# A change to a kernel

A Trainium2 kernel in raw Bass. Each change is traced through the code before it is run; then its result is given, and at the end why.

## The inputs

From the reference program:

~~~python
D_MODEL = 2048
BATCH = 1
SEQ = 256
DEPTH = 2
EPS = 1e-6
LRU_HEADS = 12
LRU_HEAD_DIM = 128
LRU_WIDTH = LRU_HEADS * LRU_HEAD_DIM
CONV_WIDTH = 4
LRU_C = 8.0
DIL_PATTERNS = ((128, 1), (512, 4), (2048, 16))
N_DIL = 3
ATT_HEADS_PER_GROUP = 4
ATT_HEAD_DIM = 128
ATT_HEADS = N_DIL * ATT_HEADS_PER_GROUP
ATT_WIDTH = ATT_HEADS * ATT_HEAD_DIM
ATT_OUT = ATT_HEADS_PER_GROUP * ATT_HEAD_DIM
EVEN_SIZES = (LRU_WIDTH, LRU_WIDTH, ATT_WIDTH, ATT_WIDTH, ATT_WIDTH, ATT_OUT)
EVEN_IN = 2 * LRU_WIDTH + 3 * ATT_WIDTH + ATT_OUT
EVEN_OUT = LRU_WIDTH + ATT_OUT
GLA_HEADS = 4
GLA_DK = 128
GLA_DV = 256
GLA_KW = GLA_HEADS * GLA_DK
GLA_VW = GLA_HEADS * GLA_DV
GLA_RANK = 16
GLA_TAU = 16.0
GLA_CHUNK = 64
SG_GROUPS = 4
SG_GROUP_DIM = 256
SG_WIDTH = SG_GROUPS * SG_GROUP_DIM
SG_CHUNK = 128
ODD_SIZES = (GLA_KW, GLA_KW, GLA_VW, GLA_RANK, GLA_VW, SG_WIDTH, SG_WIDTH, SG_WIDTH)
ODD_IN = 2 * GLA_KW + 2 * GLA_VW + GLA_RANK + 3 * SG_WIDTH
ODD_OUT = GLA_VW + SG_WIDTH
def setup_inputs(seed=0):
    out = dict(first_inputs(seed))
    for name, value in second_inputs(seed + 1).items():
        if name != "x":
            out[name + "_2"] = value
    return out
def setup_inputs(seed=0):
    import zlib
    import numpy as np
    out = dict(_drawn_inputs(seed))
    spreads = {}
    factors = {'hgrn_norm_g_2': 8.0, 'gdn_norm_g_2': 8.0, 'nsa_cmp_pos_2': 6.089}
    for name, (base, spread) in spreads.items():
        noise = np.random.default_rng([zlib.crc32(name.encode()), seed]).standard_normal(out[name].shape)
        drawn = base * np.exp(spread * noise) if base else spread * noise
        out[name] = __import__('jax').numpy.asarray(drawn.astype(out[name].dtype))
    for name, factor in factors.items():
        out[name] = (out[name] * factor).astype(out[name].dtype)
    return out
~~~

## The kernel

This version passes the check below. Parts that the changes do not touch are left out, as marked.

~~~python
from contextlib import ExitStack
import numpy as np
import concourse.bass as bass
from concourse import mybir
F32 = mybir.dt.float32
F32R = mybir.dt.float32r
I32 = mybir.dt.int32
ALU = mybir.AluOpType
ACT = mybir.ActivationFunctionType
AX = mybir.AxisListType
MUL, ADD, SUB, MAX, MIN = ALU.mult, ALU.add, ALU.subtract, ALU.max, ALU.min
D = 2048
EPS = 1e-6
SQ = 128.0 ** -0.5
NRAW = 3
NSPLIT = 5
R1 = ((1, 2), (1, 1), (1, 1))
R4 = ((7, 5), (3, 2))
R3 = ((5, 3), (7, 4), (3, 2), (1, 1), (3, 2), (2, 3))
TILE = 2048
HALF = 1024
# ... lines 22 to 27 stand in the diff
C_EPS = C_LEV + 7 * 128
C_HALF = C_EPS + 1
C_N = C_HALF + 8
COLS = [("ev_conv_w", 48), ("ev_conv_b", 12), ("ev_b_a", 12), ("ev_b_i", 12), ("ev_lam", 12),
        ("od_norm", 16), ("od_b_alpha", 4), ("od_b_s", 4), ("norm00", 16), ("norm02", 16), ("norm10", 16),
        ("norm12", 16), ("gdn_conv", 96), ("lb", 8), ("a_log", 8), ("dt_bias", 8), ("pos0", 32), ("pos1", 32),
        ("final_norm", 16)]
# ... lines 35 to 42 left out
M_G = [0, 384, 768]
M_C = 1152
M_CMP = 1536
M_VAL = M_CMP + 32
M_N = M_VAL + 32
SLOPE = [[2.0 ** (-8.0 * (g + 3 * j + 1) / 12) for j in range(4)] for g in range(3)]
SLOPE2 = [2.0 ** (-8.0 * (h + 1) / 16) for h in range(16)]
# ... lines 50 to 56 stand in the diff
    parts.append(np.full((128, 1), EPS))
    parts.append(np.full((128, 8), -0.5))
# ... lines 59 to 65 stand in the diff
            ok = (d >= 0) & (d <= most) & (d % dil == 0)
            out.append(np.where(ok, d, big))
# ... lines 68 to 74 stand in the diff
    return ap.to_broadcast(shape)
def inst(ap, i):
    return ap[:, i * 128:(i + 1) * 128]
def halves(ap):
    return ap.rearrange("p (c n) -> p c n", c=2)
def by_tile(ap):
# ... lines 81 to 130 left out
class Blank:
    def op(self, *args, **kw):
        return self
    activation = tensor_tensor = tensor_scalar = scalar_tensor_tensor = tensor_copy = reciprocal = op
# ... lines 135 to 138 left out
class Memory:
    def __init__(self, nc, ctx, a):
        self.nc, self.ctx, self.a = nc, ctx, a
        sb = self.sb
        self.raw = [sb(f"raw{i}", [128, TILE])[:, :] for i in range(NRAW)]
# ... lines 144 to 148 left out
        self.cst = sb("cst", [128, whole(C_N)])
# ... lines 150 to 154 left out
        self.ident = self.cst[:, C_ID:C_ID + 128]
        self.tri = self.cst[:, C_TRI:C_TRI + 128]
        self.gain = self.cst[:, C_GAIN:C_GAIN + 16]
        self.one = self.cst[:, C_ONE:C_ONE + 128]
# ... lines 159 to 162 left out
        for i, (name, ti, off, w, total) in enumerate(self.pieces):
            n += off == 0
            self.tile_of.append(n - 1)
            if off + w == total:
                self.last_piece.append(i)
# ... lines 168 to 175 left out
    def lev(self, level):
        return self.cst[:, C_LEV + level * 128:C_LEV + (level + 1) * 128]
    def cell(self, n, *key):
        if key not in self.cells:
            self.cells[key] = self.st_n
            self.st_n += n
            assert self.st_n <= 768
        at = self.cells[key]
        return self.st[:, at:at + n]
# ... lines 185 to 261 left out
    def layer4(self, own):
        sb = lambda n, s: self.sb("l4" + n, s, F32, own)
        self.l4_q = sb("q", [128, 16, 256])
# ... lines 265 to 269 left out
        self.l4_dm = sb("dm", [128, 512])[:, 0:448]
# ... lines 271 to 275 left out
        big = sb("big", [128, 8320])
# ... lines 277 to 294 left out
    def wait_ge(self, *event):
        if event not in self.k.value:
            assert not self.k.counted, event
            return
        name, n = self.k.value[event]
        if self.seen.get(name, 0) < n:
            self.seen[name] = n
            self.e.wait_ge(self.k.sem(name), n)
    def up(self, name, *key, frees=()):
        self.last = self.k.add(name, 1, key)
        for b in frees:
            self.k.value["free", b.i, b.n] = self.last
        return self.k.sem(self.last[0]), 1
# ... lines 308 to 372 left out
class Sync(Lane):
    def tiles(self, t0, t1):
        m = self.m
        for i, (name, ti, off, w, total) in enumerate(m.pieces):
# ... lines 377 to 382 left out
            self.e.dma_start(m.raw[t % NRAW][:, 0:total], src).then_inc(*self.landed(f"raw{t % NRAW}", t))
    def program(self):
# ... lines 385 to 387 left out
        def part(n, c0, c1):
            parts = [("x_pair", i) for i in range(c0 // 256, c1 // 256)]
            parts += [("x_in", nb, tt) for nb in range(c0 // 512, c1 // 512) for tt in range(2)]
            e.dma_start(m.x[:, :, c0:c1], xv[:, :, c0:c1]).then_inc(*self.landed(f"x_in{n}", also=parts))
        e.dma_start(m.cst[:, 0:C_TRI], m.a["cst"][:, 0:C_TRI]).then_inc(*self.landed("ident_in"))
        part(0, 0, 256)
        def quarter(i, sem):
            cut = slice(i * 512, i * 512 + 512)
            e.dma_start(m.raw[0][:, cut], m.a[name][ti][:, cut]).then_inc(*sem)
        def half(i, sem):
            cut = slice(i * HALF, i * HALF + HALF)
            e.dma_start(m.raw[1][:, cut], m.a[name][1][:, cut]).then_inc(*sem)
# ... lines 400 to 410 left out
        e.dma_start(m.cst[:, C_TRI:C_N], m.a["cst"][:, C_TRI:C_N]).then_inc(*self.landed("const_in"))
# ... lines 412 to 418 left out
class Pool(Lane):
    def rsqrt(self, n, *key):
        m = self.m
        self.wait_ge("var", *key)
        self.e.tensor_tensor(m.cell(n, "rs", *key), m.cell(n, "var", *key), m.cst[:, C_HALF:C_HALF + n],
                             ALU.pow).then_inc(*self.up("rstd", *key))
# ... lines 425 to 457 left out
        for nb in nbs:
# ... lines 459 to 463 left out
    def inverse_masks(self, H):
        m = self.m
        for level in range(1, 7):
# ... lines 467 to 470 left out
            self.e.tensor_tensor(heads(m.l3_dt[:, 0:512]), heads(m.l3_mx[:, 512:1024]),
                                 bc(m.lev(level).unsqueeze(1), [128, 4, 128]), MUL).then_inc(*self.up("gd_mask", H, level))
# ... lines 473 to 517 left out
class Scalar(Lane):
    def split(self, i):
# ... lines 520 to 524 left out
        else:
            self.wait_ge(f"raw{t % NRAW}", t)
# ... lines 527 to 529 left out
        self.e.activation(m.hi[i % NSPLIT][:, 0:w], m.raw[t % NRAW][:, off:off + w], ACT.Copy).then_inc(*self.up("hi", i))
    def split_half(self, i, half):
# ... lines 532 to 534 left out
        self.e.activation(m.hi[i][:, at], m.raw[0][:, of], ACT.Copy).then_inc(
            *(self.up("hi", i) if half else self.up("hi_half", i)))
    def square(self, norm, tt, nb, src, *event):
# ... lines 538 to 544 left out
        self.e.activation(m.sq[:, :], src, ACT.Square, accum_out=acc).then_inc(*self.up("square", norm, tt, nb))
        self.sq_written = ("square", norm, tt, nb)
    def x_hi(self, norm, i, gain):
# ... lines 548 to 550 left out
        for j in range(2):
            c = 2 * i + j
            self.e.activation(m.xhi[:, c, :], b.t[:, j * 256:(j + 1) * 256], ACT.Copy, scale=gain(c)).then_inc(
# ... lines 554 to 558 left out
        gain = lambda c: self.m.gain[:, c:c + 1]
# ... lines 560 to 562 left out
        for nb in range(4):
# ... lines 564 to 568 left out
        gain = lambda c: self.m.c("od_norm", c)
# ... lines 570 to 580 left out
        gain = lambda c: self.m.cell(16, "gain_x2")[:, c:c + 1]
# ... lines 582 to 598 left out
        gain = lambda c: self.m.c(name, c)
# ... lines 600 to 604 left out
        for nb in range(4):
# ... lines 606 to 609 left out
    def x_hi2(self, norm, i, tt, name):
# ... lines 611 to 613 left out
        for j in range(2):
            c = 2 * i + j
            self.e.activation(m.xhi[:, c, tt * 128:(tt + 1) * 128], b.t[:, j * 128:(j + 1) * 128], ACT.Copy,
                              scale=m.c(name, c)).then_inc(*self.up("xhi", norm, c, tt))
    def boundary(self, tag, part, nbs, src, root, norm=None, name=None):
# ... lines 619 to 621 left out
        for nb in nbs:
# ... lines 623 to 629 left out
        for nb in nbs:
# ... lines 631 to 650 left out
    def evict(self, out, tag, nb, q, scale=None, func=ACT.Copy):
# ... lines 652 to 658 left out
        for nb in range(2 if held else 4):
# ... lines 660 to 713 left out
    def layer1(self):
        m, e = self.m, self.e
        gain = lambda c: m.gain[:, c:c + 1]
# ... lines 717 to 728 left out
        for nb in range(3):
# ... lines 730 to 736 left out
        e.activation(s1, s1, ACT.Exp, scale=-1.0).then_inc(*self.up("lam_exp"))
        self.wait_ge("lam_exp")
        e.activation(s1, s1, ACT.Ln, bias=1.0).then_inc(*self.up("lam_ln"))
# ... lines 740 to 743 left out
        for nb in range(3):
            self.proj(4)
            for tt in range(2):
                self.wait_ge("l1_gate", 11)
                self.wait_ge("rstd", "x0")
# ... lines 749 to 751 left out
        for nb in range(6):
# ... lines 753 to 762 left out
    def sigmoids(self, n, src, tag):
        m = self.m
        for nb in range(n):
            self.proj(4)
            for q in range(2):
                k = nb * 4 + q * 2
                self.wait_ge("scaled", tag, nb, q)
# ... lines 770 to 773 left out
    def lru(self):
# ... lines 775 to 777 left out
        for now in skew(12, 3):
            for s, ch in now:
                if s == 2:
                    self.wait_ge("l1_gate", ch)
                    b = self.bank("l1_gate", ch)
                    e.activation(R[:, ch, :], b.t[:, 0:256], ACT.Sigmoid, bias=m.c("ev_b_a", ch)).then_inc(
                        *self.up("l1_r", ch))
                    e.activation(I[:, ch, :], b.t[:, 256:512], ACT.Sigmoid, bias=m.c("ev_b_i", ch)).then_inc(
# ... lines 786 to 788 left out
                    e.activation(TH[:, ch, 0:256], R[:, ch, :], ACT.Tanh, scale=c8[:, ch:ch + 1]).then_inc(
# ... lines 790 to 793 left out
        for g in range(3):
# ... lines 795 to 799 left out
            e.activation(m4, th, ACT.Ln, scale=-1.0, bias=1.0).then_inc(*self.up("l1_ln", g, 0))
            for ch in range(4 * g, 4 * g + 4):
                e.activation(R[:, ch, :], R[:, ch, :], ACT.Exp, scale=c8[:, ch:ch + 1]).then_inc(*self.up("l1_a", ch))
# ... lines 803 to 809 left out
            e.activation(th, th, ACT.Exp, scale=0.5).then_inc(*self.up("l1_root", g))
# ... lines 811 to 819 left out
    def attention1(self):
        m, e = self.m, self.e
        for t in range(8 * 2 + 5):
            if t >= 6 and t % 2 == 0 and (t - 6) // 2 < 8:
                it = (t - 6) // 2
                j, qt = it // 2, it % 2
# ... lines 826 to 841 left out
            if t >= 1 and t % 2 == 1 and (t - 1) // 2 < 8:
# ... lines 843 to 845 left out
                self.wait_ge("l1_soft", it, "neg")
                e.activation(s, s, ACT.Exp, bias=m.cell(1, "l1_neg", it), accum_out=m.cell(1, "l1_den", it)).then_inc(
# ... lines 848 to 851 left out
        for nb in range(2):
# ... lines 853 to 873 left out
    def tokens(self, tag, dst, last=False):
        for nb in range(2):
# ... lines 876 to 879 left out
            self.wait_ge("rstd", "x1")
# ... lines 881 to 883 left out
    def gla_attention(self):
# ... lines 885 to 887 left out
        for n in range(3):
            self.wait_ge("gla_diff", n)
            if n == 0:
                e.activation(x1, x0, ACT.Exp, scale=-1.0).then_inc(*self.up("da_exp", "gla", "k"))
            x = x2 if n == 1 else x0
            e.activation(x, x, ACT.Exp).then_inc(*self.up("da_exp", "gla", n))
# ... lines 894 to 906 left out
    def gla(self):
# ... lines 908 to 913 left out
        e.activation(ab, ab, ACT.Exp, scale=-1.0).then_inc(*self.up("gla_exp"))
        self.wait_ge("gla_exp")
        e.activation(ab, ab, ACT.Ln, bias=1.0).then_inc(*self.up("gla_ln"))
# ... lines 917 to 958 left out
    def layer3(self):
# ... lines 960 to 962 left out
        e.activation(e1, e1, ACT.Exp).then_inc(*self.up("lb_exp"))
# ... lines 964 to 1015 left out
    def block_tokens(self, dst, tag, nb, z=None):
# ... lines 1017 to 1025 left out
    def conv(self, H, parts=(0, 1, 2)):
        m, e = self.m, self.e
        for part in parts:
            dst = m.l3_qk[:, 4 * part:4 * part + 4, :] if part < 2 else m.l3_vt
            for c0 in (0, 2):
                for ch in (c0, c0 + 1):
                    self.wait_ge("scaled", "l3_z", 3 * H + part, 1)
# ... lines 1033 to 1036 left out
                    e.activation(dst[:, ch, :], m.l3_z[:, part * 4 + ch, 0:256], ACT.Copy,
                                 scale=m.c("gdn_conv", part * 8 + H * 4 + ch)).then_inc(*self.up("conv0", H, part, ch))
# ... lines 1039 to 1049 left out
    def gdn(self, H):
# ... lines 1051 to 1057 left out
        if H == 0:
# ... lines 1059 to 1065 left out
            e.activation(m.cell(8, "ea"), m.c("a_log", 0, 8), ACT.Exp).then_inc(*self.up("small", 1))
            self.wait_ge("small", 0)
            e.activation(sm[:, :, 8:16], bsv[:, :, 8:16], ACT.Exp, scale=-1.0).then_inc(*self.up("small", 2))
            yield
            self.wait_ge("small_v", "abs")
            e.activation(sm[:, :, 16:24], sm[:, :, 16:24], ACT.Exp, scale=-1.0).then_inc(*self.up("small", 3))
            self.wait_ge("small", 3)
            e.activation(sm[:, :, 16:24], sm[:, :, 16:24], ACT.Ln, bias=1.0).then_inc(*self.up("small", 4))
# ... lines 1074 to 1084 left out
        for now in skew(4, 3):
            for s, g in now:
# ... lines 1087 to 1093 left out
                if s == 2:
                    self.wait_ge("gd_ss", H, g)
                    b = self.bank("gd_ss", H, g)
                    e.activation(dst, b.t, ACT.Ln, bias=m.cst[:, C_EPS:C_EPS + 1]).then_inc(
                        *self.up("gd_ln", H, g, frees=[b]))
                    self.wait_ge("gd_ln", H, g)
                    e.activation(dst, dst, ACT.Exp, scale=-0.5).then_inc(*self.up("gd_root", H, g))
# ... lines 1101 to 1104 left out
        e.activation(DT, DT, ACT.Exp).then_inc(*self.up("gd_decay", H))
# ... lines 1106 to 1143 left out
    def hgrn_gates(self, g):
        f = self.m.l3_f[g]
        self.wait_ge("scaled", "l3_f", g, 1)
# ... lines 1147 to 1163 left out
    def layer4(self):
        m, e = self.m, self.e
        for tag, dst in (("l4_vs", m.l4_vs), ("l4_vw", m.l4_vw)):
            self.proj(4)
            if tag == "l4_vs":
                self.wait_all("f0")
                self.wait_ge("rstd", "x4")
            for tt in range(2):
                self.evict(dst[:, tt, :], tag, 0, tt, m.cell(2, "rs", "x4")[:, tt:tt + 1])
# ... lines 1173 to 1179 left out
        self.wait_ge("scaled", "l4_small", 0, 0)
# ... lines 1181 to 1203 left out
    def place_heads(self, n):
        self.placed += 1
        for k in range(4 * n, 4 * n + 4, 2):
            self.to_lhs("l4", self.m.l4_q[:, k:k + 2, :], k, 2, ("used", self.l4_last + n), ("l4_o", 2 * (k + 1) + 1))
# ... lines 1208 to 1226 left out
    def attention4(self):
        m, e = self.m, self.e
        for t in range(32 * 2 + 5):
            if t >= 6 and t % 2 == 0 and (t - 6) // 2 < 32:
                it = (t - 6) // 2
                h, qt = it // 2, it % 2
                self.wait_ge("l4_pv", it)
                b = self.bank("l4_pv", it)
                e.activation(m.l4_q[:, h, qt * 128:(qt + 1) * 128], b.t[:, 0:128], ACT.Copy).then_inc(
# ... lines 1236 to 1247 left out
                b = self.bank("l4_pT", it, 1)
                e.activation(pt[0:15, 512:640], b.t[0:15, 0:128], ACT.Copy).then_inc(*self.up("l4_moved", it, 1, frees=[b]))
            if t >= 1 and t % 2 == 1 and (t - 1) // 2 < 32:
                it = (t - 1) // 2
                nk = 128 * (it % 2 + 1)
                s = m.l4_s[it % 3]
# ... lines 1254 to 1261 stand in the diff
            yield
    def turned(self, tag, i, nb, half):
        m = self.m
        yield
        for tt in range(2):
            self.wait_ge("f_T", tag, nb, tt)
            if half:
                self.wait_ge("acc", "down" + tag, 0, 3)
# ... lines 1270 to 1273 left out
    def ffn(self, layer):
# ... lines 1275 to 1277 left out
        r = m.cell(2, "rs", norm)
        for half, blocks in enumerate((range(0, 6), range(6, 11))):
            for i, nb in enumerate(blocks):
# ... lines 1281 to 1284 left out
                self.wait_ge("rstd", norm)
                for tt in range(2):
# ... lines 1287 to 1289 left out
                    e.activation(m.f_t[(2 * nb + tt) % 4], b.t, ACT.Silu, scale=r[:, tt:tt + 1]).then_inc(
# ... lines 1291 to 1293 left out
            for nb in range(4):
# ... lines 1295 to 1298 left out
                self.wait_ge("acc", "down" + tag, half, nb)
                for tt in range(2):
                    ms = m.f_m[:, tt, nb * 512:(nb + 1) * 512]
                    b = self.bank("acc", "down" + tag, half, nb, tt)
                    if half == 0:
                        e.activation(ms, b.t, ACT.Copy).then_inc(*self.up("f_m0", tag, nb, tt, frees=[b]))
                    else:
                        self.square("m" + tag, tt, nb, ms, "out", "down" + tag, 1, nb, tt)
        if layer == 0:
            self.boundary("down" + tag, 1, (3,), m.f_m, "m" + tag, "x4", "norm10")
            self.bg(self.entry_post("x4", "f0", "norm10"))
        else:
            self.boundary("down" + tag, 1, (3,), m.f_m, "m" + tag)
# ... lines 1312 to 1321 left out
class Vector(Lane):
    def __init__(self, k, m, e, name):
        super().__init__(k, m, e, name)
        self.due = []
# ... lines 1326 to 1335 left out
    def split(self, i):
# ... lines 1337 to 1340 left out
        self.e.tensor_tensor(m.lo[i % NSPLIT][:, 0:w], m.raw[t % NRAW][:, off:off + w],
                             m.hi[i % NSPLIT][:, 0:w].bitcast(F32), SUB).then_inc(*self.up("lo", i))
    def split_half(self, i, half):
# ... lines 1344 to 1346 left out
        self.e.tensor_tensor(m.lo[i][:, at], m.raw[0][:, of], m.hi[i][:, at].bitcast(F32), SUB).then_inc(
            *(self.up("lo", i) if half else self.up("lo_half", i)))
    def mean_root(self, n, scale, *key):
        m = self.m
        self.wait_ge("sum", *key)
        self.e.tensor_scalar(m.cell(n, "var", *key), m.cell(n, "sum", *key), scale, EPS, MUL, ADD).then_inc(
            *self.up("var", *key))
    def rstd(self, norm):
# ... lines 1355 to 1381 left out
    def entry_first(self):
        gain = lambda c: self.m.gain[:, c:c + 1]
# ... lines 1384 to 1388 left out
        self.rstd("x0")
        yield
        self.wait_ge("ident_in")
        self.diag("x0", self.m.cell(2, "rs", "x0"), "rstd", "x0")
# ... lines 1393 to 1395 left out
    def entry_out(self):
        gain = lambda c: self.m.c("od_norm", c)
# ... lines 1398 to 1406 left out
        self.diag("x1", self.m.cell(2, "rs", "x1"), "rstd", "x1")
# ... lines 1408 to 1410 left out
    def entry_final(self):
        m, e = self.m, self.e
        gx, r, s = m.cell(16, "gain_x2"), m.cell(2, "rs", "fin"), m.cell(2, "scale_x2")
        gain = lambda c: gx[:, c:c + 1]
# ... lines 1415 to 1427 left out
        self.wait_ge("rstd", "fin")
# ... lines 1429 to 1441 left out
        self.rstd("x2")
        yield
        self.wait_ge("rstd", "x2")
        e.tensor_tensor(s, r, m.cell(2, "rs", "x2"), MUL).then_inc(*self.up("scale_x2"))
# ... lines 1446 to 1448 left out
    def entry_post(self, norm, tag, name):
        gain = lambda c: self.m.c(name, c)
# ... lines 1451 to 1456 left out
        self.rstd(norm)
        yield
        if norm == "x4":
            self.diag(norm, self.m.cell(2, "rs", norm), "rstd", norm)
# ... lines 1461 to 1473 left out
    def root(self, norm, tt):
# ... lines 1475 to 1479 left out
    def boundary(self, tag, part, nbs, src, root, gpost, loaded, out, norm=None, name=None):
        self.ahead()
        self.feed()
        for nb in nbs:
            self.add(src, tag, part, nb, 0, "acc0")
        for nb in nbs[:-1]:
            self.gain(src, nb, 0, root, gpost, loaded)
        self.root(root, 0)
        self.gain(src, 3, 0, root, gpost, loaded)
        if norm is None:
            self.post(src, root, out, 0, 0)
            for nb in nbs[:-1]:
                self.add(src, tag, part, nb, 1)
            for nb in range(1, 3):
                self.post(src, root, out, nb, 0)
            self.add(src, tag, part, 3, 1)
            self.post(src, root, out, 3, 0)
            self.root(root, 1)
            self.gain(src, 3, 1, root, gpost, loaded)
            for nb in range(4):
                self.post(src, root, out, nb, 1)
            return
        self.feed()
        self.post(src, root, out, 0, 0)
        for nb in nbs[:-1]:
            self.add(src, tag, part, nb, 1)
        self.post(src, root, out, 1, 0)
# ... lines 1507 to 1510 left out
        self.root(root, 1)
# ... lines 1512 to 1514 left out
        for nb in range(2):
            self.post(src, root, out, nb, 1)
        for i in range(4):
            self.x_lo2(norm, i, 1, name)
        self.post(src, root, out, 2, 0)
        self.post(src, root, out, 2, 1, "gain_pool" if len(nbs) > 1 else "gain")
        self.post(src, root, out, 3, 0)
        self.post(src, root, out, 3, 1, "gain_pool")
        self.used += 4
    def evict(self, out, tag, nb, q, scale=None):
# ... lines 1525 to 1528 left out
        r = bc(m.rb[:, :].unsqueeze(1), [128, 2, 256])
        if scale is None:
            t = self.e.tensor_tensor(o, halves(b.t), r, MUL)
        else:
            t = self.e.scalar_tensor_tensor(out=o, in0=halves(b.t), scalar=scale, in1=r, op0=MUL, op1=MUL)
        t.then_inc(*self.up("scaled", tag, nb, q, frees=[b]))
    def pair_block(self, outs, tag, nb, scale=None, *events):
        for q in range(2):
            self.proj(2)
# ... lines 1538 to 1545 stand in the diff
            self.evict_pair(*self.due.pop(0))
# ... lines 1547 to 1553 stand in the diff
        for f in range(2):
# ... lines 1555 to 1560 stand in the diff
            t = e.tensor_tensor(o, o, r, MUL)
        else:
            t = e.scalar_tensor_tensor(out=o, in0=o, scalar=scale, in1=r, op0=MUL, op1=MUL)
        t.then_inc(*self.up("scaled", tag, nb, q))
    def evict_small(self, out, tag, n):
        self.wait_ge("acc", tag, 0)
        b = self.bank("acc", tag, 0, 0)
        self.e.tensor_tensor(out, b.t[0:n, 0:256], self.m.rb[0:n, :], MUL).then_inc(*self.up("scaled", tag, 0, 0, frees=[b]))
# ... lines 1569 to 1582 left out
    def add(self, dst, tag, part, nb, tt, event="acc"):
# ... lines 1584 to 1588 left out
        for nb in range(2 if held else 4):
# ... lines 1590 to 1600 left out
        self.e.tensor_tensor(dst[:, tt, ns], dst[:, tt, ns], gpost[:, ns], MUL).then_inc(*self.up("gain", norm, nb, tt))
    def post(self, src, norm, tag, nb, tt, gain="gain"):
# ... lines 1603 to 1605 left out
        self.wait_ge("rstd", norm, tt)
        self.wait_ge(gain, norm, nb, tt)
        self.e.scalar_tensor_tensor(out=xs, in0=src[:, tt, ns], scalar=m.cell(1, "rs", norm, tt), in1=xs, op0=MUL,
                                    op1=ADD).then_inc(*self.up("x_post", tag, nb, tt))
    def headnorm(self, tag, o, nh, dv, gb, gate, sq, *events):
# ... lines 1611 to 1619 left out
        for tt in range(2):
            r = m.cell(nh, "rs", tag, tt)
            oo = o[:, tt, :].rearrange("p (h e) -> p h e", h=nh)
            self.wait_ge("rstd", tag, tt)
            e.tensor_tensor(oo, oo, bc(r.unsqueeze(2), [128, nh, dv]), MUL).then_inc(*self.up("hn", tag, tt, 0))
# ... lines 1625 to 1629 left out
            g = gb if gb.shape[1] == n else bc(gb.unsqueeze(1), [128, nh, dv])
# ... lines 1631 to 1636 left out
    def gated_norm(self, tag, o, gb, n, sq):
# ... lines 1638 to 1641 left out
        for tt in range(2):
            g4 = gate[:, tt, :].rearrange("p (h e) -> p h e", h=4)
            e.tensor_tensor(g4, g4, bc(gb.unsqueeze(1), [128, 4, 128]), MUL).then_inc(*self.up("hn", tag, tt))
# ... lines 1645 to 1650 left out
        for tt in range(2):
            r = m.cell(4, "rs", tag, tt)
            self.wait_ge("rstd", tag, tt)
# ... lines 1654 to 1661 left out
    def decayed(self, tag, g):
        m, e = self.m, self.e
        S, T, C, At = m.l3_s, m.l3_t, m.l3_c, m.l3_ha
        ident, strict = (m.cst[:, c:c + 128] for c in (C_ID, C_TRI - 1))
        four = lambda ap: bc(ap.unsqueeze(1), [128, 4, 128])
        D, at = m.l3_d, 0
        for now in skew(9, 3):
            for s, it in now[::-1]:
                if s == 0 and it > 1:
# ... lines 1671 to 1681 left out
                    e.tensor_tensor(a, a, bc(pair[:, i, 1:2], [128, n, w]), MUL)
                    e.tensor_tensor(b, b, bc(pair[:, j, 0:1], [128, n, w]), MUL).then_inc(*self.up("da_up", tag, it))
# ... lines 1684 to 1713 left out
    def layer1(self):
        m, e = self.m, self.e
        gain = lambda c: m.gain[:, c:c + 1]
# ... lines 1717 to 1746 left out
        e.tensor_scalar(s2, lam, -1.0, 0.0, MUL, MAX).then_inc(*self.up("lam", "neg"))
        self.wait_ge("lam", "neg")
# ... lines 1749 to 1756 left out
        for nb in range(3):
            self.proj(4)
        self.finish()
        for tag, dst, scale in (("l1_q", m.l1_r, SQ), ("l1_k", m.l1_i, None)):
# ... lines 1761 to 1778 left out
        for nb in range(n):
# ... lines 1780 to 1785 left out
    def lru(self):
        m, e = self.m, self.e
        R, I, TH, xa, xc, ga = m.l1_r, m.l1_i, m.l1_xa, m.l1_xa, m.l1_xc, m.l1_ga
        for now in skew(12, 3):
            for s, ch in now:
                if s == 0:
                    o = xc[:, ch, :]
                    self.wait_ge("scaled", "l1_xa", ch // 4, ch % 4 // 2)
# ... lines 1794 to 1836 left out
    def attention1(self):
        m, e = self.m, self.e
        for t in range(8 * 2 + 5):
            if t >= 6 and t % 2 == 0 and (t - 6) // 2 < 8:
                it = (t - 6) // 2
                j, qt = it // 2, it % 2
# ... lines 1843 to 1849 left out
            if t >= 1 and t % 2 == 1 and (t - 1) // 2 < 8:
                it = (t - 1) // 2
                j, qt = it // 2, it % 2
                nk = 128 * (qt + 1)
# ... lines 1854 to 1858 left out
                for g in range(3):
                    bk, o = self.bank("l1_scores", it, g // 2), (g % 2) * 256
                    mo = M_G[g] + (128 if qt else 0)
                    e.scalar_tensor_tensor(out=s[:, g * nk:(g + 1) * nk], in0=m.l1_dm[:, mo:mo + nk],
                                           scalar=-SLOPE[g][j], in1=bk.t[:, o:o + nk], op0=MUL, op1=ADD).then_inc(
                        *self.up("l1_soft", it, g, frees=[bk] if g else ()))
                self.wait_ge("l1_soft", it, 2)
                mx, nm = m.cell(1, "l1_mx", it), m.cell(1, "l1_neg", it)
                e.tensor_reduce(mx, s[:, 0:3 * nk], AX.X, MAX).then_inc(*self.up("l1_soft", it, "max"))
                self.wait_ge("l1_soft", it, "max")
                e.tensor_scalar(nm, mx, -1.0, None, MUL).then_inc(*self.up("l1_soft", it, "neg"))
            if t >= 3 and t % 2 == 1 and (t - 3) // 2 < 8:
# ... lines 1871 to 1875 left out
                e.reciprocal(rd, m.cell(1, "l1_den", it)).then_inc(*self.up("l1_p", it, 0))
# ... lines 1877 to 1895 left out
        for nb in range(4):
# ... lines 1897 to 1907 left out
    def gla_attention(self):
# ... lines 1909 to 1923 left out
        self.wait_ge("scaled", "l2_q", 0, 1)
        self.wait_ge("scaled", "l2_k", 0, 1)
# ... lines 1926 to 1961 left out
    def gla(self):
# ... lines 1963 to 1996 left out
        e.tensor_tensor(W4, W4, bc(m.tri.unsqueeze(1), [128, 4, 128]), MUL).then_inc(*self.up("gate_w"))
        for tt in range(2):
# ... lines 1999 to 2006 left out
            e.tensor_tensor(z, z, bc(mu.unsqueeze(2), [128, 4, 256]), SUB).then_inc(*self.up("gate_mu", tt, 2))
            yield
        for tt in range(2):
# ... lines 2010 to 2015 left out
            self.wait_ge("rstd", "gate", tt)
            e.tensor_tensor(z, z, bc(m.cell(4, "rs", "gate", tt).unsqueeze(2), [128, 4, 256]), MUL).then_inc(
# ... lines 2018 to 2046 left out
    def layer3(self):
# ... lines 2048 to 2052 left out
        e.reciprocal(e2, e1).then_inc(*self.up("lb", 1))
# ... lines 2054 to 2123 left out
    def conv(self, H, parts=(0, 1, 2)):
# ... lines 2125 to 2143 left out
    def start_inverse(self, H, tt):
# ... lines 2145 to 2148 left out
        e.tensor_tensor(T, L4[:, :, tt * 2, :], bc(m.lev(0).unsqueeze(1), [128, 4, 128]), MUL).then_inc(
            *self.up("gd_t0", H, tt, 0))
        self.wait_ge("gd_t0", H, tt, 0)
        e.tensor_tensor(T, bc(m.ident.unsqueeze(1), [128, 4, 128]), T, SUB).then_inc(*self.up("gd_t0", H, tt, 1))
    def gdn(self, H):
# ... lines 2154 to 2161 left out
        if H == 0:
# ... lines 2163 to 2167 left out
            e.reciprocal(be, be).then_inc(*self.up("small_v", "beta"))
            e.tensor_tensor(ld, bsv[:, :, 0:8], bc(m.c("dt_bias", 0, 8).unsqueeze(1), [128, 2, 8]), ADD).then_inc(
# ... lines 2170 to 2184 left out
        if H == 0:
# ... lines 2186 to 2188 left out
            e.tensor_tensor(ld, ld, bc(m.cell(8, "ea").unsqueeze(1), [128, 2, 8]), MUL).then_inc(*self.up("small_v", "mul"))
# ... lines 2190 to 2193 left out
        for now in skew(4, 3):
            for s, g in now:
                if s == 2:
                    x2 = qk[:, 2 * g:2 * g + 2, :].rearrange("p c n -> p (c n)")
                    self.wait_ge("gd_root", H, g)
                    e.scalar_tensor_tensor(out=x2, in0=x2, scalar=SQ if g < 2 else 1.0,
# ... lines 2200 to 2202 left out
        for now in skew(4, 3):
            for s, h in now:
                if s == 0:
# ... lines 2206 to 2210 left out
                    e.tensor_copy(lb_.rearrange("p (a n) -> p a n", a=2), bc(sm[:, :, 24 + hd + h:25 + hd + h], [128, 2, 128]))
                    e.tensor_copy(bb_.rearrange("p (a n) -> p a n", a=2),
                                  bc(sm[:, :, 8 + hd + h:9 + hd + h], [128, 2, 128])).then_inc(*self.up("gd_bcast", H, h))
# ... lines 2214 to 2228 left out
        for bi in (0, 2):
            e.tensor_tensor(d4[:, :, bi, :], d4[:, :, bi, :], bc(m.tri.unsqueeze(1), [128, 4, 128]), MUL).then_inc(
# ... lines 2231 to 2283 left out
    def hgrn(self, g):
# ... lines 2285 to 2289 left out
        before = "gd1" if g == 0 else "hg0"
# ... lines 2291 to 2304 left out
        self.wait_ge("scaled", "l3_q", g, 1)
# ... lines 2306 to 2315 left out
    def layer4(self):
        m, e = self.m, self.e
        self.proj(4)
        for i, (tag, dst) in enumerate((("l4_kc", m.l4_kc), ("l4_vc", m.l4_vc), ("l4_ks", m.l4_ks), ("l4_kw", m.l4_kw))):
            for q in range(2):
                self.proj(2)
                if (i, q) == (0, 0):
                    self.entered()
                    self.wait_all("f0")
                self.evict_pair(dst[:, 2 * q:2 * q + 2, :], tag, 0, q)
            if i == 1:
                self.bg(self.compress(), (5, 4))
        self.proj(4)
        self.proj_small()
# ... lines 2330 to 2342 stand in the diff
            self.heads(n)
            if n == 3:
                self.between = None
                self.finish()
            self.out_part("nsa_out", n, [n], dst=m.l4_m, last=n == 3, first=n == 0, norm="m4", gpost=m.l4_gpost,
                          loaded="l_gbc4", held=n == 3)
        self.boundary("nsa_out", 3, (2, 3), m.l4_m, "m4", m.l4_gpost, "l_gbc4", "l4", "x5", "norm12")
        self.bg(self.entry_post("x5", "l4", "norm12"))
        self.ends("l4")
    def place_heads(self, n):
        self.placed += 1
        for k in range(4 * n, 4 * n + 4, 2):
            self.to_lhs("l4", self.m.l4_q[:, k:k + 2, :], k, 2)
    def compress(self):
# ... lines 2357 to 2361 left out
        for which, src, tag in ((0, m.l4_kc, "l4_kc"), (1, m.l4_vc, "l4_vc")):
            pos = m.c(f"pos{which}", 0, 32)
            self.wait_ge("scaled", tag, 0, 1)
            if which:
                self.wait_ge("cmp_o", 0)
            for g in range(4):
                s3 = src[:, g, :].rearrange("p (j l) -> p j l", l=16)
                for half in range(2):
                    e.tensor_tensor(r4[:, g, :, half * 16:half * 16 + 16], s3[:, half:half + 15, :],
                                    bc(pos[:, half * 16:half * 16 + 16].unsqueeze(1), [128, 15, 16]), ADD).then_inc(
                        *self.up("cmp_x", which, g, half))
                yield
# ... lines 2374 to 2379 stand in the diff
        for t in range(32 * 2 + 5):
            if t >= 6 and t % 2 == 0 and (t - 6) // 2 < 32:
                self.f.add(("o", (t - 6) // 2))
            if t >= 1 and t % 2 == 1 and (t - 1) // 2 < 32:
                it = (t - 1) // 2
                h, qt = it // 2, it % 2
                nk = 128 * (qt + 1)
                s = m.l4_s[it % 3]
                b0, b1 = self.bank("l4_scores", it, 0), self.bank("l4_scores", it, 1)
# ... lines 2389 to 2402 stand in the diff
                e.tensor_reduce(mx[:, 0:2], s3, AX.X, MAX).then_inc(*self.up("l4_soft", it, "max"))
# ... lines 2404 to 2410 stand in the diff
                nk = 128 * (qt + 1)
                s = m.l4_s[it % 3]
                rg = m.cell(3, "l4_rg", it)
                g3 = m.l4_gl[:, qt, 3 * h:3 * h + 3]
                v0 = 384 + 32 + qt * 16
                self.wait_ge("l4_exp", it, 2)
                e.reciprocal(rg, m.cell(3, "l4_den", it)).then_inc(*self.up("l4_p", it, 0))
                self.wait_ge("l4_p", it, 0)
                self.wait_ge("l4_gl")
                for i, (ap, gate) in enumerate(((s[:, 0:nk], g3[:, 1:2]), (s[:, nk:2 * nk], g3[:, 2:3]),
# ... lines 2421 to 2423 left out
                e.tensor_tensor(s[:, 512:527], s[:, 512:527], dm[:, v0:v0 + 15], MUL).then_inc(*self.up("l4_p", it, 4))
# ... lines 2425 to 2439 left out
    def ffn(self, layer):
# ... lines 2441 to 2443 left out
        r = m.cell(2, "rs", norm)
        for half, blocks in enumerate((range(0, 6), range(6, 11))):
            for i, nb in enumerate(blocks):
# ... lines 2447 to 2449 left out
                self.wait_ge("rstd", norm)
# ... lines 2451 to 2457 left out
            for nb in range(4):
# ... lines 2459 to 2462 left out
                if half:
                    for tt in range(2):
                        self.add(m.f_m, "down" + tag, 1, nb, tt)
                    for tt in range(2):
                        self.gain(m.f_m, nb, tt, "m" + tag, m.f_g, "l_gbc" + tag)
        if layer == 0:
            self.boundary("down" + tag, 1, (3,), m.f_m, "m" + tag, m.f_g, "l_gbc" + tag, tag, "x4", "norm10")
            self.bg(self.entry_post("x4", "f0", "norm10"))
        else:
            self.boundary("down" + tag, 1, (3,), m.f_m, "m" + tag, m.f_g, "l_gbc" + tag, tag)
# ... lines 2473 to 2480 left out
class Tensor(Lane):
# ... lines 2482 to 2519 left out
    def two_tiles(self, name, tiles, ready, lhs=None, turn=None):
# ... lines 2521 to 2523 left out
        for tt in range(2):
            for n, (tag, ti, k0, starts, ends) in enumerate(tiles):
                for hf in range(2):
# ... lines 2527 to 2529 left out
                    if tt == 0:
                        held.append(self.expect(name, ti, hf * HALF))
# ... lines 2532 to 2750 left out
        for nb in range(4):
# ... lines 2752 to 2813 left out
        for nb in range(3):
            block("l1_xa", nb, nb, "B")
        self.bg(self.lru(), R1[0])
        for nb in range(3):
# ... lines 2818 to 2820 left out
        for nb in range(3):
# ... lines 2822 to 2857 left out
    def attention1(self):
        m = self.m
        for t in range(8 * 2 + 5):
            if t >= 5 and t % 2 == 1 and (t - 5) // 2 < 8:
                it = (t - 5) // 2
                j, qt = it // 2, it % 2
                kt = qt + 1
                bk = self.take("ps", "l1_pv", it)
                self.wait_ge("l1_moved", it, qt)
# ... lines 2867 to 2883 left out
            if t % 2 == 0 and t // 2 < 8:
                it = t // 2
                j, qt = it // 2, it % 2
                nk, off = 128 * (qt + 1), 128 * qt
                b = [self.take("ps", "l1_scores", it, i) for i in range(2)]
                self.wait_ge("scaled", "l1_k", 2, 1)
# ... lines 2890 to 2950 left out
    def gla(self):
        m = self.m
        bks = [self.take("ps", "gla_mm", i) for i in range(2)]
        self.wait_ge("scaled", "l2_al", 0, 0)
# ... lines 2955 to 3034 left out
    def conv(self, H, parts=(0, 1, 2)):
# ... lines 3036 to 3187 left out
    def layer4(self):
        m = self.m
        x = self.normed("x4")
        block = lambda tag, nb, i, mode, head=None: self.block((tag, nb), "nsa_in", i, mode, x, head)
        block("l4_vs", 0, 7, "A", self.head("x4", "f0"))
# ... lines 3193 to 3197 left out
        self.project_small(("l4_small", 0), "nsa_small", 48, "x4")
# ... lines 3199 to 3201 left out
        for i in range(4):
            block("l4_q", i, i, "B")
# ... lines 3204 to 3243 left out
    def attention4(self):
        m = self.m
        for t in range(32 * 2 + 5):
            if t >= 5 and t % 2 == 1 and (t - 5) // 2 < 32:
                it = (t - 5) // 2
                h, qt = it // 2, it % 2
                gs = slice(h // 4 * 128, (h // 4 + 1) * 128)
                kt = qt + 1
# ... lines 3252 to 3270 left out
                self.e.transpose(b1.t[0:15, 0:128], s[:, 512:527], m.ident).then_inc(*self.up("l4_pT", it))
            if t % 2 == 0 and t // 2 < 32:
                it = t // 2
                while ("q", it // 8) not in self.f:
                    yield
                h, qt = it // 2, it % 2
# ... lines 3277 to 3283 stand in the diff
                self.mm(b1.t[:, 0:15], q, m.l4_kcm[:, g * 15:(g + 1) * 15]).then_inc(*self.up("l4_scores", it))
            yield
    def turned(self, tag, nb):
        m = self.m
        yield
        for tt in range(2):
# ... lines 3290 to 3296 left out
    def ffn(self, layer):
# ... lines 3298 to 3301 left out
        for half, blocks in enumerate((range(0, 6), range(6, 11))):
# ... lines 3303 to 3308 left out
            for nb in range(4):
                at = nb * 11 + half * 6
                self.project(("down" + tag, half, nb), f"ffn_down{layer}", range(at, at + len(blocks)), "A", h,
                             (m.f_hh, m.f_hl), tail=2 if (half, nb) == (1, 3) else 0,
                             turn=None if layer else self.end("x4", "f0"))
        if layer == 0:
            self.bg(self.entry_post("x4", "f0"))
# ... lines 3316 to 3323 left out
def schedule():
# ... lines 3325 to 3331 left out
    def small(name, n):
        out.append((name, None, 0, 16 * n, 16 * n))
# ... lines 3334 to 3378 left out
def arrange(i):
    def tiles(w, paired=()):
# ... lines 3381 to 3385 left out
        return np.ascontiguousarray(out)
    def small(w):
        return np.ascontiguousarray(w.reshape(16, 128, -1).transpose(1, 0, 2).reshape(128, -1))
    def cols(v):
        return v.reshape(-1, 128).T
    def rows(v):
        return np.ascontiguousarray(np.broadcast_to(v.reshape(1, -1), (128, v.size)))
    f = {k: np.asarray(v) for k, v in i.items()}
    d = {"x": f["x"], "cst": constants(cols(f["ev_norm"][0])), "dist": distances()}
    dist = d["dist"]
    d["dist4"] = np.ascontiguousarray(dist[:, M_C:M_N])
# ... lines 3397 to 3399 left out
    d["ev_wa"] = np.ascontiguousarray(f["ev_w_a"][0].transpose(1, 0, 2).reshape(128, -1))
    d["ev_wi"] = np.ascontiguousarray(f["ev_w_i"][0].transpose(1, 0, 2).reshape(128, -1))
    od = f["od_w_in"][0]
    d["od_in"] = tiles(np.concatenate([od[:, 0:2048], od[:, 2064:6160]], axis=1), PAIRED["od_in"])
# ... lines 3404 to 3408 left out
    d["w_s"] = np.ascontiguousarray(f["od_w_s"][0].transpose(2, 0, 1).reshape(128, -1))
# ... lines 3410 to 3451 left out
~~~

## The check

Each version is built for the chip and then run in the instruction-level simulator with its race detector on. The run must end, and the outputs must be finite and agree with the reference within bounds. A version can fail by a data race, a semaphore race, a deadlock, NaN or inf, wrong values, a read of memory that it has not written, or a refusal by the build. The simulator fills memory that was never written with NaN and refuses most reads of bytes that still belong to an earlier tile.

## Change 1, to the kernel above

~~~diff
--- before.py
+++ after.py
@@ -22,6 +22,7 @@
 LNEXP = "natural_log_exp_and_others"
 C_ID = 0
 C_GAIN = 128
+C_SLOPE = 144
 C_TRI = 256
 C_ONE = 384
 C_LEV = 512
@@ -50,7 +51,8 @@
 def constants(gain):
     s = np.arange(128)[:, None]
     t = np.arange(128)[None, :]
-    parts = [np.eye(128), gain, np.zeros((128, 112)), s <= t, np.ones((128, 128))]
+    slopes = np.broadcast_to(-np.asarray(SLOPE2) / SQ, (128, 16))
+    parts = [np.eye(128), gain, slopes, np.zeros((128, 96)), s <= t, np.ones((128, 128))]
     for level in range(7):
         h = 1 << level
         parts.append((s // (2 * h) == t // (2 * h)) & (s // h != t // h))
@@ -59,7 +61,7 @@
     return np.concatenate([np.asarray(x, np.float32) for x in parts], axis=1)
 def distances():
     out = []
-    big = 1e32
+    big = 1e27
     for dil, most in ((1, 128), (4, 512), (16, 2048), (1, 512)):
         for base, n in ((0, 128), (128, 256)):
             d = base + np.arange(128)[:, None] - np.arange(n)[None, :]
@@ -68,7 +70,7 @@
     for keep in (False, True):
         for base in (0, 128):
             d = base + np.arange(128)[:, None] - (16 * np.arange(15)[None, :] + 31)
-            v = (d >= 0) if keep else np.where(d >= 0, d, big)
+            v = (d >= 0) if keep else np.where(d >= 0, d, np.where((d >= 0).any(axis=1, keepdims=True), big, 0))
             out += [v, np.zeros((128, 1))]
     return np.concatenate([np.asarray(x, np.float32) for x in out], axis=1)
 def bc(ap, shape):
@@ -1254,8 +1256,8 @@
                 mx, den = m.cell(3, "l4_mx", it), m.cell(3, "l4_den", it)
                 self.wait_ge("l4_soft", it, "neg")
                 for i, ap in enumerate((s[:, 0:nk], s[:, nk:2 * nk], s[:, 512:527])):
-                    e.activation(ap, ap, ACT.Exp, bias=mx[:, i:i + 1], accum_out=den[:, i:i + 1]).then_inc(
-                        *self.up("l4_exp", it, i))
+                    e.activation(ap, ap, ACT.Exp, bias=mx[:, i:i + 1], scale=m.cell(2, "l4_up")[:, it % 2:it % 2 + 1],
+                                 accum_out=den[:, i:i + 1]).then_inc(*self.up("l4_exp", it, i))
             if t % 2 == 0 and t // 2 < 32:
                 while ("q", t // 2 // 8) not in self.f:
                     yield
@@ -1538,8 +1540,8 @@
             for event in events:
                 self.wait_ge(*event)
             self.evict_pair(outs[q], tag, nb, q, scale)
-    def evict_later(self, out, tag, nb, q, scale=None):
-        self.due.append((out, tag, nb, q, scale))
+    def evict_later(self, out, tag, nb, q, scale=None, raw=False):
+        self.due.append((out, tag, nb, q, scale, raw))
     def step(self):
         super().step()
         while self.due:
@@ -1547,7 +1549,7 @@
     def finish(self):
         super().finish()
         self.step()
-    def evict_pair(self, out, tag, nb, q, scale=None):
+    def evict_pair(self, out, tag, nb, q, scale=None, raw=False):
         m, e = self.m, self.e
         o = out if len(out.shape) == 3 else halves(out)
         self.wait_ge("acc", tag, nb, q)
@@ -1555,6 +1557,8 @@
             b = self.bank("acc", tag, nb, q, f)
             e.tensor_reduce(o[:, f, :], b.t.rearrange("p (a n) -> p n a", a=2), AX.X, ADD).then_inc(
                 *self.up("summed", tag, nb, q, f, frees=[b]))
+        if raw:
+            return
         self.wait_ge("summed", tag, nb, q, 1)
         r = bc(m.rb[:, :].unsqueeze(1), [128, 2, 256])
         if scale is None:
@@ -2330,13 +2334,15 @@
         self.wait_ge("spread", "x4")
         self.evict_small(m.sq[0:48, 0:256], "l4_small", 48)
         self.finish()
+        self.score_factors()
         self.bg(self.attention4(), R4[0])
         self.l4_last = self.used + 28
         self.placed, self.between = 0, self.heads_between
         for i in range(4):
             for q in range(2):
                 self.proj(2)
-                (self.evict_later if i else self.evict_pair)(m.l4_q[:, i * 4 + 2 * q:i * 4 + 2 * q + 2, :], "l4_q", i, q, SQ)
+                (self.evict_later if i else self.evict_pair)(m.l4_q[:, i * 4 + 2 * q:i * 4 + 2 * q + 2, :], "l4_q", i, q,
+                                                             raw=True)
             self.f.add(("q", i))
         self.rate = R4[1]
         for n in range(4):
@@ -2374,6 +2380,17 @@
             for q in range(8):
                 yield
             yield
+    def score_factors(self):
+        m, e = self.m, self.e
+        r, root = m.cell(2, "rs", "x4"), m.cell(2, "l4_root")
+        slope = m.cell(32, "l4_slope").rearrange("p (a h) -> p a h", a=2)
+        self.wait_ge("rstd", "x4")
+        e.reciprocal(root, r).then_inc(*self.up("l4_factor", "root"))
+        e.tensor_scalar(m.cell(2, "l4_up"), r, SQ, None, MUL).then_inc(*self.up("l4_factor", "up"))
+        e.tensor_scalar(m.cell(2, "l4_down"), r, -SQ, None, MUL).then_inc(*self.up("l4_factor", "down"))
+        self.wait_ge("l4_factor", "root")
+        e.tensor_tensor(slope, bc(m.cst[:, C_SLOPE:C_SLOPE + 16].unsqueeze(1), [128, 2, 16]),
+                        bc(root.unsqueeze(2), [128, 2, 16]), MUL).then_inc(*self.up("l4_factor", "slope"))
     def attention4(self):
         m, e = self.m, self.e
         dm = m.l4_dm
@@ -2389,14 +2406,16 @@
                 mo = 128 if qt else 0
                 s3 = s[:, 0:2 * nk].rearrange("p (a n) -> p a n", a=2)
                 sc = s[:, 512:527]
+                slope = m.cell(32, "l4_slope")[:, 16 * qt + h:16 * qt + h + 1]
                 self.wait_ge("l4_scores", it)
                 self.wait_ge("l_dm4")
+                self.wait_ge("l4_factor", "slope")
                 if it >= 3:
                     self.wait_ge("l4_pT", it - 3)
-                e.scalar_tensor_tensor(out=s3, in0=bc(dm[:, mo:mo + nk].unsqueeze(1), [128, 2, nk]), scalar=-SLOPE2[h],
+                e.scalar_tensor_tensor(out=s3, in0=bc(dm[:, mo:mo + nk].unsqueeze(1), [128, 2, nk]), scalar=slope,
                                        in1=b0.t.rearrange("p (a n) -> p a n", a=2)[:, :, 0:nk], op0=MUL, op1=ADD).then_inc(
                     *self.up("l4_soft", it, 0, frees=[b0]))
-                e.scalar_tensor_tensor(out=sc, in0=dm[:, 384 + qt * 16:384 + qt * 16 + 15], scalar=-SLOPE2[h],
+                e.scalar_tensor_tensor(out=sc, in0=dm[:, 384 + qt * 16:384 + qt * 16 + 15], scalar=slope,
                                        in1=b1.t[:, 0:15], op0=MUL, op1=ADD).then_inc(*self.up("l4_soft", it, 1, frees=[b1]))
                 mx = m.cell(3, "l4_mx", it)
                 self.wait_ge("l4_soft", it, 0)
@@ -2404,7 +2423,8 @@
                 self.wait_ge("l4_soft", it, 1)
                 e.tensor_reduce(mx[:, 2:3], sc, AX.X, MAX).then_inc(*self.up("l4_soft", it, "maxc"))
                 self.wait_ge("l4_soft", it, "maxc")
-                e.tensor_scalar(mx, mx, -1.0, None, MUL).then_inc(*self.up("l4_soft", it, "neg"))
+                e.tensor_scalar(mx, mx, m.cell(2, "l4_down")[:, qt:qt + 1], None, MUL).then_inc(
+                    *self.up("l4_soft", it, "neg"))
             if t >= 3 and t % 2 == 1 and (t - 3) // 2 < 32:
                 it = (t - 3) // 2
                 h, qt = it // 2, it % 2
@@ -3277,7 +3297,7 @@
                 g, nk = h // 4, 128 * (qt + 1)
                 q = m.l4_q[:, h, qt * 128:(qt + 1) * 128]
                 b0, b1 = (self.take("ps", "l4_scores", it, i) for i in range(2))
-                self.wait_ge("scaled", "l4_q", g, 1)
+                self.wait_ge("summed", "l4_q", g, 1, 1)
                 self.wait_ge("cmp_kc")
                 self.mm(b0.t[:, 0:nk], q, m.l4_ks[:, g, 0:nk])
                 self.mm(b0.t[:, 256:256 + nk], q, m.l4_kw[:, g, 0:nk], start=False)
~~~

### Trace

1. The hunks, in order.
 - `C_SLOPE = 144`: a column name in `cst`.
 - `constants`: `np.zeros((128, 112))` becomes `slopes` (16 columns) and 96 zeros.
 - `big`: 1e32 becomes 1e27 for every distance table.
 - Compressed distances: a row with no valid key gets 0 instead of `big`.
 - Scalar `attention4`: the Exp takes a per-partition `scale` from cell `l4_up`.
 - `evict_later` and `evict_pair` (with its caller in `step`): new argument `raw`, which returns after the two reduces.
 - Vector `layer4`: calls `score_factors()` and evicts q with `raw=True` and no SQ.
 - `score_factors`: new cells `l4_root` (2), `l4_up` (2), `l4_down` (2), `l4_slope` (32), and new event name `l4_factor`.
 - Vector `attention4`: pointer slope, a new wait, and `mx` times `l4_down`.
 - Tensor `attention4`: waits `("summed", "l4_q", g, 1, 1)` instead of `("scaled", "l4_q", g, 1)`.

2. Constant layout. The eye fills 0..127, gain 128..143, slopes 144..159 and zeros 160..255, so `s <= t` still starts at 256 = `C_TRI`. `decayed` reads `C_TRI - 1` as the zero column of its strict mask; column 255 is the last of the 96 zeros. `np.broadcast_to` of 16 values to (128, 16) is valid, since `SLOPE2` has 16 entries.

3. Who writes columns 144..159 before Vector reads them? `e.dma_start(m.cst[:, 0:C_TRI], ...)` with `ident_in` covers them. `score_factors` does not wait for it, but Vector's `entry_first` does: `self.wait_ge("ident_in")` comes before `diag("x0", ...)`, long before layer 4 on the same queue. The read is of landed data.

4. The algebra. In the old code q was multiplied by r (through `m.rb`) and SQ. Now raw score S gives s' = S + dist · (−SLOPE2/SQ)/r, and Exp takes s' · SQ·r, which is SQ·r·S − SLOPE2·dist. The bias is max(s')·(−SQ·r). The r must follow the query token: the score output comes from `self.mm(b0.t[:, 0:nk], q, ...)` with q as stationary operand, so the partition is the query. `rs x4` column tt is used as a per-token scale in Scalar's `evict`, so column `qt` is right. For it = 0, columns 0 of `l4_up` and `l4_down` and column 0 of `l4_slope` are used; for it = 17, h = 8, qt = 1, slope column 24; for it = 31, column 16 + 15 = 31 of 32. The layout "(a h)" with h = 16 matches, and `it % 2` on Scalar equals `qt`.

5. Does the scaled Exp overflow at masked keys? A masked entry is about −0.707·11.3·1e27/r, near −8e27/r, which stays finite unless 1/r exceeds about 4e10; times SQ·r it is near −7e26 and Exp gives 0. A row whose keys are all masked would be dangerous: the rounded bias no longer cancels the product exactly, and a residue near 1e27·2^-24 could be positive, hence inf. That applies to compressed rows p < 31 at base 0, where even j = 0 gives d = p − 31 < 0. The new `np.where(...any(axis=1, keepdims=True), big, 0)` puts 0 there, so s' is just S, the maximum's exponential is about 1, and `dm[:, v0:v0 + 15]` later multiplies by a zero keep mask. At base 128, d = 97 + p for j = 0 is valid. The four banded tables always hold d = 0 on the diagonal. Attention 1 with 1e27·2^-8 or more still drives Exp to 0.

6. `score_factors`, instruction by instruction. `reciprocal(root, r)` follows `wait_ge("rstd", "x4")`, an event Scalar already awaits under that name. `up` and `down` read only r. The slope multiply reads `root` after `wait_ge("l4_factor", "root")`. Operands are [128, 2, 16] on all three sides, SBUF, partition 0. Could the root wait be met by another increment? `up` and `down` follow on Vector's strict FIFO, the same form as `l4_soft` 0 and 1 followed by a wait for 0. `attention4` waits for `slope`, the fourth increment, before the pointer scalars `slope` and `l4_down` are read, which respects the Trainium skill's warning that a VectorE read-after-write through a [P,1] scalar needs a semaphore.

7. Scalar reads `l4_up` with no wait on `l4_factor`. It waits `("l4_soft", it, "neg")`, incremented by a Vector instruction issued after Vector itself waited for `slope`, by which point `up` had completed. The chain orders the read.

8. The raw eviction. `due` now holds six-tuples, and `self.evict_pair(*self.due.pop(0))` passes them as out, tag, nb, q, scale, raw; other callers get `raw=False`. For block 0 the calls are direct and for 1..3 delayed; both accept `raw=True`. The banks are freed in the reduces, so no PSUM release is lost. Event `("summed", "l4_q", g, 1, 1)` is raised for f = 1 of q = 1, after heads 4g..4g+3 are written. Every q operand is complete.

9. What else did the old `scaled` wait cover? It counted past the scaling of `l4_ks` and `l4_kw`, which the score matmuls read. Does a count on `summed` cover those writes? They are earlier Vector instructions, with `evict_small` and the four factor instructions in between. VectorE is strict FIFO per the Trainium skill, and Vector waits on `l4_factor` root before reaching the q evictions, so an instruction issued after the key scaling has been seen complete. The kernel relies on the same completion order where `tensor_copy(lb_...)` has no increment and only the following copy raises `gd_bcast`. A bare-SBUF race does not follow. `cmp_kc` stays for the compressed keys.

10. Other waiters on `("scaled", "l4_q", ...)` would trip the assert in `wait_ge`; none stands in the printed lines. Lines 1181–1203 and 3204–3243 are left out. The later overwrite of `l4_q` by Scalar waits `l4_pv`, downstream of the score matmul.

11. Space. Cells grow by 38 columns against the 768 assert; softmax 4 takes 9·32 = 288, and the full total cannot be formed. One event name is added. Operand forms (pointer scalar in `scalar_tensor_tensor`, pointer `scale` and `bias` in Exp) appear elsewhere in the kernel with the same engines.

12. Weighing. No certain fault is found. The riskiest new access is the Tensor read of `l4_ks`, `l4_kw` and `l4_q` under the `summed` wait; it is closed by Vector's in-order execution together with its own `l4_factor` wait ahead of the q reduces. The all-masked rows are closed by the zero distance. What remains is the cell limit and unprinted waiters. The forecast is that the version passes.

Verdict before the run: it passes the check (chance of passing: 84 in 100).

### Result

The version passed the check. It also gave the right result on a Trainium2 chip.

## Why change 1 passed

A near version produced NaN or inf:

~~~text
NonfiniteError: dt.float32@l4s0_set+512:[[544, 128], [1, 15]]_acted has 255 nonfinite elements, 13.28125%
~~~

From that version to this one:

~~~diff
--- before.py
+++ after.py
@@ -71,5 +71,5 @@
         for base in (0, 128):
             d = base + np.arange(128)[:, None] - (16 * np.arange(15)[None, :] + 31)
-            v = (d >= 0) if keep else np.where(d >= 0, d, big)
+            v = (d >= 0) if keep else np.where(d >= 0, d, np.where((d >= 0).any(axis=1, keepdims=True), big, 0))
             out += [v, np.zeros((128, 1))]
     return np.concatenate([np.asarray(x, np.float32) for x in out], axis=1)
~~~

The change moves `rstd` and `SQ` out of q into the Exp: `bias=mx[:, i:i + 1], scale=m.cell(2, "l4_up")[...]`, where `mx` is the maximum times `l4_down`. The two factors are exact negatives, but the bias is rounded when stored, while the Exp applies scale and bias as one fused multiply-add with a single rounding (Trainium skill, "ScalarE: Activation LUTs"). At the maximum the result is therefore the rounding residue of the product, not zero.

For ordinary scores that residue is tiny. In a row whose keys are all masked, the maximum itself is of the size of `big`. For the first head it is about 7e26 after scaling, and a residue can be near 1e19. Where that is positive, Exp overflows to inf; where negative, it gives 0.

The compressed table at base 0 has 31 such rows, since j = 0 gives d = p - 31. The new `np.where((d >= 0).any(axis=1, keepdims=True), big, 0)` puts 0 there, and the keep mask later zeroes the row.

The near version keeps `big`. Its message names `l4s0_set+512` with 15 columns, the compressed scores after the activation. 255 of 1920 elements is 13.28125%, which equals 17 full rows of 15, likely those of the 31 with a positive residue.

The trace in hindsight. Step 5 decided it: it named the all-masked compressed rows p < 31, the rounded bias that no longer cancels, a positive residue leading to inf, and the line that closes it. The near run's message confirms that path. Step 9's order of the key scaling before the score matmul and step 7's chain to `l4_up` are settled by the pass in the simulator; the chip run also gave the right result. Step 10 on other waiters for `("scaled", "l4_q", ...)` rested partly on left-out lines, and step 11 could not form the cell total; the build that passed settles both.

To carry over. When a softmax's scale moves into the Exp as a per-partition factor with a separately rounded bias, check rows in which every key carries the large mask value: the cancellation at the maximum is no longer exact, and its residue grows with that value.
